# A change to a kernel

A Trainium2 kernel in raw Bass. Each change is traced through the code before it is run; then its result is given, and at the end why.

## The inputs

From the reference program:

~~~python
D_MODEL = 1024
BATCH = 1
SEQ = 2048
DEPTH = 1
D_MIX = D_MODEL
HEAD_DIM = 64
W_A = D_MIX // 4
W_B = D_MIX // 4
W_C = D_MIX - W_A - W_B
N_HEADS_A = W_A // HEAD_DIM
N_Q_HEADS = W_C // HEAD_DIM
GQA_GROUP = 4
N_KV_HEADS = N_Q_HEADS // GQA_GROUP
KV_W = N_KV_HEADS * HEAD_DIM
CHUNK = 128
CONV_WIDTH = 31
CONV_PAD = CONV_WIDTH // 2
WINDOW = 128
BLOCK = 128
N_BUCKETS = 32
MAX_DISTANCE = 128
LN_EPS = 1e-5
NEG_INF = -1e30
DEEPNORM_ALPHA = (2 * DEPTH) ** 0.25
DEEPNORM_BETA = (8 * DEPTH) ** -0.25
SPLITS = (W_A, W_A, W_A,
          W_B, W_B, W_B,
          W_C, KV_W, KV_W, W_C)
D_IN = 3 * W_A + 3 * W_B + 2 * W_C + 2 * KV_W
ATTN_WIDTH = 3 * D_MODEL // 4
N_ATTN_HEADS = ATTN_WIDTH // HEAD_DIM
CONV_WIDTH_2 = D_MODEL - ATTN_WIDTH
MIX_WIDTH = ATTN_WIDTH + CONV_WIDTH_2
IN_WIDTH = 4 * ATTN_WIDTH + 4 * CONV_WIDTH_2
CONV_K = 3
DILATED_PATTERNS = ((128, 1), (512, 4), (2048, 16))
ROPE_THETA = 10000.0
NORM_EPS = 1e-6
_drawn_inputs = setup_inputs
def setup_inputs(seed=0):
    out = dict(first_inputs(seed))
    for name, value in second_inputs(seed + 1).items():
        if name != "x":
            out[name + "_2"] = value
    return out
def setup_inputs(seed=0):
    import zlib
    import numpy as np
    out = dict(_drawn_inputs(seed))
    spreads = {}
    factors = {'gmlp_ln_g': 7.308,
     'gmlp_ln_b': 8.0,
     'b_spatial': 3.601,
     'conv_b': 8.0,
     'conv_ln_g': 6.17,
     'conv_ln_b': 8.0,
     'attn_sink': 64.0,
     'rel_bias': 3.238,
     'norm_pre_g_2': 3.735,
     'norm_post_g_2': 46.444}
    for name, (base, spread) in spreads.items():
        noise = np.random.default_rng([zlib.crc32(name.encode()), seed]).standard_normal(out[name].shape)
        drawn = base * np.exp(spread * noise) if base else spread * noise
        out[name] = __import__('jax').numpy.asarray(drawn.astype(out[name].dtype))
    for name, factor in factors.items():
        out[name] = (out[name] * factor).astype(out[name].dtype)
    return out
~~~

## The kernel

This version passes the check below. Parts that the changes do not touch are left out, as marked.

~~~python
import concourse.bass as bass
from concourse import mybir
F32 = mybir.dt.float32
FR = mybir.dt.float32r
FH = mybir.dt.float16
BF = mybir.dt.bfloat16
ALU = mybir.AluOpType
ACT = mybir.ActivationFunctionType
S, D = 2048, 1024
NT = S // 128
NEG = -1e30
LN_EPS = 1e-5
RMS_EPS = 1e-6
DEEPNORM = 2 ** 0.25
PATTERNS = (1, 4, 16)
PSCALE = 1024.0
# ... lines 17 to 36 left out
        for sem, n in flat(after):
# ... lines 38 to 40 left out
    def do(self, fn, *after, sem=None, by=1):
        self.wait(*after)
        ins = fn(self.eng)
        if sem is None:
            return None
        ins.then_inc(sem.h, by)
        return sem.bump(by)
class Ring:
    def __init__(self, bufs, sems=None):
        self.bufs, self.sems = bufs, sems
        self.free = [[] for _ in bufs]
        self.i = -1
    def take(self):
        self.i = (self.i + 1) % len(self.bufs)
        free, self.free[self.i] = self.free[self.i], []
        return self.i, self.bufs[self.i], free
def two_block_program(nc, A, out, ctx, stack):
    pe, act, dve, pool, sp = (Queue(e) for e in (nc.tensor, nc.scalar, nc.vector, nc.gpsimd, nc.sync))
    queues = (pe, act, dve, pool, sp)
    sems = []
# ... lines 61 to 70 left out
    d_st, d_ev, d_lo, d_mx, d_nm, d_pt, d_cv = (sem("dve_" + n) for n in ("st", "ev", "lo", "mx", "nm", "pt", "cv"))
    g_pw, g_w, g_el = (sem("pool_" + n) for n in ("pw", "w", "el"))
    m_first, m_const = sem("dma_first"), sem("dma_const")
    slot_sems = {}
    def slots(name, n):
        if name not in slot_sems:
            slot_sems[name] = [sem(f"dma_{name}{i}") for i in range(n)]
        return slot_sems[name]
# ... lines 79 to 85 left out
    def sb(name, shape, dt=F32, scope=ctx):
        return scope.enter_context(nc.sbuf_tensor(name, shape, dt))
# ... lines 88 to 92 left out
        def take(self):
            self.i = (self.i + 1) % len(self.ids)
            b = self.ids[self.i]
            free, bank_free[b] = bank_free[b], []
            return b, banks[b], free
# ... lines 98 to 132 left out
    class Norm:
# ... lines 134 to 142 left out
        def fetch(self, g):
            tiles = []
            for t in range(4):
                i, x, free = self.xs.take()
                r = (4 * g + t) * 128
                tiles.append((i, x, sp.do(lambda e: e.dma_start(x[:], self.src[r:r + 128, :]), free, sem=self.xs.sems[i], by=16)))
            self.fetched = tiles
        def scale(self, g):
            st, mv, rs = self.st, self.mv, self.rs
# ... lines 152 to 194 left out
    class Weights:
        def __init__(self, tag, scope, w, n=2, width=256):
# ... lines 197 to 200 left out
        def load(self, cols, fast=False):
            i, raw, free = self.raw.take()
            at = 0
            for c, n in cols:
                t = sp.do(lambda e, raw=raw, at=at, c=c, n=n: e.dma_start(raw[:, :, at:at + n], self.w[:, :, c:c + n]),
                          free, sem=self.raw.sems[i], by=16)
                at += n
            j, hb, hfree = self.hi.take()
            hi, lo = hb[:], self.lo[j][:]
            (q1_, s1_), (q2_, s2_) = ((act, a_hi), (dve, d_lo)) if fast else ((pool, g_w), (pool, g_w))
            t_h = q1_.do(lambda e: copy_hi(q1_)(e, hi, raw[:]), t, hfree, sem=s1_)
            t_l = q2_.do(lambda e: e.tensor_tensor(lo, raw[:], f(hi), ALU.subtract), t_h, hfree, sem=s2_)
            self.raw.free[i] = [t_l]
            return j, hi, lo, t_l
# ... lines 215 to 223 left out
    class Dense:
        def __init__(self, weights, xh, xl, bk):
            self.w, self.xh, self.xl, self.bk, self.loaded = weights, xh, xl, bk, []
        def load(self, chunk, fast=False):
            self.loaded.append((chunk, self.w.load(chunk[0], fast)))
# ... lines 229 to 255 left out
        def run(self, chunks, then=None):
            order = list(chunks) + ([then] if then else [])
            if not self.loaded:
                self.load(order[0])
            for n, c in enumerate(chunks):
                if n + 1 < len(order):
                    self.load(order[n + 1])
                chunk, w = self.loaded.pop(0)
                assert chunk is c
                for g in range(4):
                    self.group(chunk, w, g)
        def run_with_norm(self, norm, first, second, then):
            norm.scale(0)
            self.load(first, fast=True)
            for g in range(4):
                t = norm.turn(g, self.bk)
                if g == 0:
                    self.load(second, fast=True)
                if g < 3:
                    norm.fetch(g + 1)
                    norm.scale(g + 1)
# ... lines 277 to 283 stand in the diff
        return list(flat(x if isinstance(x, list) else [x]))
    class Stage:
        def __init__(self, tag, scope, n=3, t=2, halves=True):
            self.f = Ring([sb(f"{tag}s{i}", [128, 512], scope=scope) for i in range(n)], slots("sf", 4))
            halves = 2 if halves else 0
            self.h = Ring([sb(f"{tag}sh{i}", [128, 512], FR, scope=scope) for i in range(halves)], slots("sh", 2))
            self.l = Ring([sb(f"{tag}sl{i}", [128, 512], FR, scope=scope) for i in range(halves)], slots("sl", 2))
            self.t = Ring([sb(f"{tag}st{i}", [128, 512], scope=scope) for i in range(t)])
        def store(self, ring, i, buf, dst, src, after):
            t = sp.do(lambda e: e.dma_start(dst, src), after, sem=ring.sems[i], by=16)
# ... lines 294 to 304 left out
        def silu2(self, dst_of):
            def evacuate(bank, i, t):
                k, tb, tfree = self.t.take()
                t1 = act.do(lambda e: e.activation(tb[:], bank[:], ACT.Tanh, scale=0.5), t, tfree, sem=a_ev)
                j, buf, free = self.f.take()
                t2 = dve.do(lambda e: e.scalar_tensor_tensor(buf[:], tb[:], 1.0, bank[:], ALU.add, ALU.mult), t1, free, sem=d_ev)
                self.t.free[k] = [t2]
                dst, nat = dst_of(i)
                self.store(self.f, j, buf, dst, buf[:].rearrange("p (u c) -> p u c", u=2) if nat else buf[:], t2)
                return t2
            return evacuate
        def split(self, src, scale, t, hi_dst, lo_dst, shape=None):
# ... lines 317 to 319 left out
            t2 = dve.do(lambda e: e.scalar_tensor_tensor(lb[:], src, scale, f(hb[:]), ALU.mult, ALU.subtract), t1, lfree, sem=d_lo)
# ... lines 321 to 325 left out
    class Values:
        def __init__(self, tag, scope, tiles, heads, ones=False):
            self.nt, self.nh, self.ones = tiles, heads, ones
            self.o = Ring([sb(f"{tag}vo{i}", [128, tiles, heads, 194 if ones else 192], BF, scope=scope) for i in range(2)], slots("vo", 2))
            self.t_one = [pool.do(lambda e: e.memset(o[:, :, :, 64:66], 1.0), sem=g_el) for o in self.o.bufs] if ones else None
            self.r = Ring([sb(f"{tag}vr{i}", [128, 512], scope=scope) for i in range(2)])
        def split(self, bank, t, dst):
# ... lines 333 to 340 left out
            t2 = dve.do(lambda e: e.tensor_tensor(view(r[:]), view(bank[:]), part(0), ALU.subtract), t1, rfree, sem=d_lo)
            t3 = act.do(lambda e: e.activation(part(1), view(r[:]), ACT.Copy), t2, sem=a_hi)
            t4 = dve.do(lambda e: e.tensor_tensor(part(2), view(r[:]), part(1), ALU.subtract), t3, sem=d_lo)
# ... lines 344 to 347 left out
    ug = scratch("ug", [S, 256])
    yab = scratch("yab", [S, 512])
    sbg = scratch("sbg", [S, 256])
    scg = scratch("scg", [S, 512])
# ... lines 352 to 359 left out
    AU, AV, AG, BA, BB, BG, CQ, CK, CV, CG = 0, 256, 512, 768, 1024, 1280, 1536, 2048, 2176, 2304
    with stack() as sc:
# ... lines 362 to 365 left out
        mm = Dense(wts, xh, xl, bk)
# ... lines 367 to 371 left out
        with stack() as s2:
            stg = Stage("s0", s2, n=0, t=0)
# ... lines 374 to 380 left out
            def kv_evac(bank, i, t):
# ... lines 382 to 384 left out
                rows = slice(512 * (i - 4), 512 * (i - 4) + 512)
# ... lines 386 to 397 left out
        with stack() as s2:
            stg = Stage("s1", s2, halves=False)
# ... lines 400 to 403 left out
            def conv_chunk(c):
                state = {}
                def evacuate(bank, i, t):
# ... lines 407 to 411 left out
                        t1 = act.do(lambda e: e.activation(ain[:, cols], bank[:], ACT.Copy, scale=0.5), t, conv_state["free"], sem=a_ev)
# ... lines 413 to 416 left out
                    t2 = dve.do(lambda e: e.scalar_tensor_tensor(ain[:, cols], tb[:], 1.0, ain[:, cols], ALU.add, ALU.mult),
# ... lines 418 to 441 left out
            def bias_steps():
                ld = slots("ld", 8)
# ... lines 444 to 449 left out
                t4 = pe.do(lambda e: e.matmul(bank[0:8, :], relb[:], oneh[:], start=True, stop=True), bfree, t1, t2, sem=p_mm)
                t5 = dve.do(lambda e: e.tensor_tensor(mrow[:], bank[0:8, :], mrow[:], ALU.add), t4, t3, sem=d_ev)
                bank_free[b] = [t5]
                t6 = sp.do(lambda e: e.dma_start(toep, mrow[:]), t5, sem=ld[4], by=16)
                for h in range(8):
                    i, rev, free = brev.take()
                    src = bass.AP(toep.tensor, h * 512, [[1, 128], [1, 384]])
                    t7 = sp.do(lambda e: e.dma_start(rev[:], src), t6, free, sem=brev.sems[i], by=16)
# ... lines 458 to 464 left out
                    bout.free[j] = [sp.do(lambda e: e.dma_start(biasd[:, h, :], o[:]), t9, sem=bout.sems[j], by=16)]
# ... lines 466 to 473 left out
            def ug_chunk(c):
                def evacuate(bank, i, t):
# ... lines 476 to 483 left out
                    t2 = dve.do(lambda e: e.scalar_tensor_tensor(th, th, 1.0, view[:, :, 128:256], ALU.add, ALU.mult), t1, sem=d_ev)
                    t3 = dve.do(lambda e: e.scalar_tensor_tensor(o, th, 0.5, uu, ALU.mult, ALU.mult), t2, free, sem=d_ev)
                    stg.t.free[k] = [t3]
                    stg.store(stg.f, j, buf, ug[256 * i:256 * i + 256, 128 * c:128 * c + 128].rearrange("(u p) c -> p u c", p=128), o, t3)
# ... lines 488 to 490 left out
            av = [[(AV, 256)], "n", None]
            chunks = [conv0,
                      ([(CG, 256)], "n", with_late(stg.silu2(nat(scg, 0)))), ([(BG, 256)], "n", with_late(stg.silu2(nat(sbg, 0)))),
                      ([(BA + 128, 128), (BB + 128, 128)], "f", conv_chunk(1)),
                      ([(AU, 128), (AG, 128)], "n", with_late(ug_chunk(0))), ([(AU + 128, 128), (AG + 128, 128)], "n", with_late(ug_chunk(1)))]
            mm.run(chunks, av)
            some_late(99)
            phase_end()
        with stack() as s2:
# ... lines 500 to 508 stand in the diff
            rows_ = {n: sb("row" + n, [128, 256], scope=s2) for n in ("ag", "ab", "cg", "cb")}
            t_ws = sp.do(lambda e: e.dma_start(ws[:], A["w_spatial"][0].rearrange("h i j -> i h j")), sem=ld[0], by=16)
            for n, a in (("ag", "gmlp_ln_g"), ("ab", "gmlp_ln_b"), ("cg", "conv_ln_g"), ("cb", "conv_ln_b")):
                t_rows = sp.do(lambda e: e.dma_start(rows_[n][:], A[a][0].partition_broadcast(128)), sem=ld[1], by=16)
# ... lines 513 to 515 left out
                    try:
                        next(task)
                    except StopIteration:
                        tasks.remove(task)
            def with_tasks(evacuate, start=None):
# ... lines 521 to 527 stand in the diff
            def moments(src, after):
                k, (st, mv, rs), free = small.take()
                for u in range(2):
                    t = dve.do(lambda e: e.bn_stats(st[:, u, :], src[:, u, :]), after, free, sem=d_st)
                for u in range(2):
                    t = dve.do(lambda e: e.bn_aggr(mv[:, u, :], st[:, u, :]), t, sem=d_st)
                return k, mv, rs, rsqrt(rs[:, :, 0], mv[:, :, 1], LN_EPS, t)
            def normalise(dst, src, m, after):
                k, mv, rs, t_r = m
                for u in range(2):
                    t = dve.do(lambda e: e.tensor_scalar(dst[:, u, :], src[:, u, :], mv[:, u, 0:1], rs[:, u, :], ALU.subtract, ALU.mult),
                               t_r, after, sem=d_ev)
                small.free[k] = [t]
                return t
            def affine(v, gain, shift, after):
                wide = [128, 2, 256]
                t = pool.do(lambda e: e.tensor_tensor(v[:], v[:], rows_[gain][:].unsqueeze(1).to_broadcast(wide), ALU.mult), after, t_rows, sem=g_el)
                return pool.do(lambda e: e.tensor_tensor(v[:], v[:], rows_[shift][:].unsqueeze(1).to_broadcast(wide), ALU.add), t, sem=g_el)
            def spatial_weights():
                yield
                b, bank, bfree = mm.bk.take()
                pe.wait(bfree, t_ws)
                for h in range(4):
                    t = pe.do(lambda e: e.transpose(bank[:, 128 * h:128 * h + 128], ws[:, h, :], ident[:]), sem=p_tr if h == 3 else None)
                wflat = wsh[:].rearrange("p h i -> p (h i)")
                t1 = act.do(lambda e: e.activation(wflat, bank[:], ACT.Copy), t, sem=a_hi)
                t2 = dve.do(lambda e: e.tensor_tensor(wsl[:].rearrange("p h i -> p (h i)"), bank[:], f(wflat), ALU.subtract), t1, sem=d_lo)
# ... lines 555 to 568 stand in the diff
                yield
                b, bank, bfree = mm.bk.take()
                pe.wait(bfree, t_l, spatial_w)
                for h in range(4):
                    hs = slice(64 * h, 64 * h + 64)
                    t = products(bank[:, 128 * h:128 * h + 128], lambda _: (wsh[:, h, :], wsl[:, h, :]), lambda _: (vh[:, :, hs], vl[:, :, hs]), 1, p_mm)
                spatial_free[:] = [t]
                for h in range(4):
                    hs = slice(64 * h, 64 * h + 64)
                    t2 = dve.do(lambda e: e.scalar_tensor_tensor(
# ... lines 579 to 591 stand in the diff
                for q in range(4):
                    u, c = q // 2, q % 2
                    t = pe.do(lambda e: e.transpose(bank[:, 128 * q:128 * q + 128], y[:, c, 128 * u:128 * u + 128], ident[:]), sem=p_tr if q == 3 else None)
# ... lines 595 to 601 stand in the diff
                yield
                l, tb, tfree = stg.t.take()
                th = tb[:].rearrange("p (u c) -> p u c", u=2)
                t = act.do(lambda e: e.activation(th, v[:], ACT.Tanh, scale=0.5), t, tfree, sem=a_ev)
# ... lines 606 to 613 stand in the diff
                tasks.append(spatial(i, k, v, t1))
# ... lines 615 to 623 stand in the diff
    with stack() as s1:
        Y = sb("Y", [128, NT, 512], scope=s1)
        wo_hi, wo_lo = (sb("wo" + n, [128, 8, D], FR, scope=s1) for n in "hl")
        class OutWeights:
            def __init__(self, tag, scope, w, width, bufs, now=True):
                self.width, self.n = width, D // width
                self.w = w.rearrange("(t p) n -> p t n", p=128)
                self.raw = Ring([sb(f"{tag}R{i}", [128, 8, width], scope=scope) for i in range(bufs)], slots("ow", 4))
                self.loaded, self.bufs = [], bufs
                if now:
                    self.load_next(True)
            def load_next(self, ok):
                if ok:
                    for _ in range(self.bufs):
                        self.load()
            def load(self):
                c = len(self.loaded)
                if c < self.n:
                    i, r, free = self.raw.take()
                    cs = slice(self.width * c, self.width * c + self.width)
                    self.loaded.append((i, r, cs, sp.do(lambda e: e.dma_start(r[:], self.w[:, :, cs]), free, sem=self.raw.sems[i], by=16)))
            def split(self, hi, lo, qh_, qh_sem, ql_, ql_sem):
                self.hi, self.lo, done = hi, lo, []
                for c in range(self.n):
                    i, r, cs, t = self.loaded[c]
                    t1 = qh_.do(lambda e: copy_hi(qh_)(e, self.hi[:, :, cs], r[:]), t, sem=qh_sem)
                    done.append(ql_.do(lambda e: e.tensor_tensor(self.lo[:, :, cs], r[:], f(self.hi[:, :, cs]), ALU.subtract), t1, sem=ql_sem))
# ... lines 651 to 654 left out
        with stack() as sc:
            bias = sb("bias", [128, 8, 384], scope=sc)
            kT = [sb(f"kT{n}", [128, S], FR, scope=sc) for n in ("A", "B", "l")]
# ... lines 658 to 691 left out
            def scores(n, h, qs):
# ... lines 693 to 703 left out
                m_ = qs["mx"]
# ... lines 705 to 710 left out
            def exps(u):
                w, h, qs, (i, sm) = u["w"], u["h"], u["qs"], u["sm"]
                m_ = qs["mx"]
                k, pb, pfree = pr.take()
                t = act.do(lambda e: e.activation(
                    pb[:, 0:w], sm[:, 0:w], ACT.Exp, bias=m_[:, 0, h:h + 1], scale=-1.0, accum_out=m_[:, 2, h:h + 1]),
                    u["t_sm"], pfree, qs["mxfree"], sem=a_ex)
                smr.free[i] = [t]
                u["p"], u["t_p"] = (k, pb), t
                if h == 7:
                    qs["t_ex"] = t
                    t1 = dve.do(lambda e: e.tensor_tensor(m_[:, 3, :], sink[:], m_[:, 0, :], ALU.add), u["t_sm"], sem=d_nm)
                    qs["t_sink"] = act.do(lambda e: e.activation(m_[:, 4, :], m_[:, 3, :], ACT.Exp), t1, sem=a_ev)
            def turn1(u):
# ... lines 725 to 732 left out
                u["t_h"] = act.do(lambda e: e.activation(ph[:, 0:w], bank[:, 0:w], ACT.Copy, scale=PSCALE), t, pfree, sem=a_pt)
# ... lines 734 to 740 left out
            def gather(u):
# ... lines 742 to 746 left out
                pe.wait(u["t_h"], u["t_l"], t_v[0:(u["t0"] + u["nk"] + 3) // 4], qs["obank"][2])
# ... lines 748 to 754 left out
                pth.free[i] = [t]
                if h == 7:
                    finish(u["n"], t, qs)
            def finish(n, t, qs):
# ... lines 759 to 772 stand in the diff
                flight.insert(0, scores(*new) if new else None)
                old = flight[4] if len(flight) > 4 else None
                if old:
                    turn1(old)
# ... lines 777 to 784 left out
            for n in range(NT):
# ... lines 786 to 789 left out
                mi, m_, mfree = mx.take()
                gi = gring.take()
                t_gate = sp.do(lambda e, n=n, g=gi[1]: e.dma_start(g[:], scg[128 * n:128 * n + 128, :]), gi[2], sem=gring.sems[gi[0]], by=16)
                qs = {"buf": qbuf[1], "t": qbuf[2], "mx": m_, "mxi": mi, "mxfree": mfree, "gate": gi, "t_gate": t_gate}
# ... lines 794 to 796 left out
                if n % 4 == 3:
                    qring.free[qbuf[0]] = [qs["last"]]
            for _ in range(6):
                step(None)
            phase_end()
        with stack() as sc:
            yin = Ring([sb(f"yin{i}", [128, 512], scope=sc) for i in range(3)], slots("yin", 3))
            yt = Ring([[sb(f"yt{n}{i}", [128, 8, 128], FR, scope=sc) for n in "hl"] for i in range(3)])
            bc = {n: sb("bc" + n, [128, D], scope=sc) for n in ("g", "b", "pg", "pb")}
            xr = Ring([sb(f"xr{i}", [128, D], scope=sc) for i in range(5)], slots("xr", 5))
            xo = slots("xo", 5)
# ... lines 808 to 817 stand in the diff
                t_y = sp.do(lambda e: e.dma_start(yb[:], yab[128 * s_:128 * s_ + 128, :]), free, sem=yin.sems[i], by=16)
                k, xb, xfree = xr.take()
                t_x = sp.do(lambda e: e.dma_start(xb[:], x[128 * s_:128 * s_ + 128, :]), xfree, sem=xr.sems[k], by=16)
                return {"s": s_, "y": (i, yb, t_y), "x": (k, xb), "t_x": t_x}
            def residual(u):
                s_, (k, xb) = u["s"], u["x"]
                t = dve.do(lambda e: e.tensor_scalar(xb[:], xb[:], mu_in[:, s_:s_ + 1], rs_in[:, s_:s_ + 1], ALU.subtract, ALU.mult), u["t_x"], sem=d_ev)
                t = pool.do(lambda e: e.tensor_tensor(xb[:], xb[:], bc["g"][:], ALU.mult), t, t_g, sem=g_el)
                u["t_x"] = pool.do(lambda e: e.tensor_tensor(xb[:], xb[:], bc["b"][:], ALU.add), t, sem=g_el)
            def turn(u):
                i, yb, t_y = u["y"]
                j, (yh, yl), free = yt.take()
                for half in range(2):
# ... lines 831 to 838 left out
                    t2 = dve.do(lambda e: e.tensor_tensor(yl[:, ks, :], flat_bank, f(yh[:, ks, :]), ALU.subtract), t1, free, sem=d_lo)
# ... lines 840 to 843 left out
            def project(u):
                (j, yh, yl), (k, xb) = u["yt"], u["x"]
                pe.wait(u["t_yt"])
                for h in range(2):
# ... lines 848 to 851 left out
                    t_z = dve.do(lambda e: e.tensor_tensor(xb[:, cs], bank[:], xb[:, cs], ALU.add), t, u["t_x"], sem=d_ev)
                    bank_free[b] = [t_z]
                    t_s = dve.do(lambda e: e.bn_stats(st[:, k, 6 * h:6 * h + 6], xb[:, cs]), t_z, sem=d_st)
                yt.free[j] = [t]
                t_a = dve.do(lambda e: e.bn_aggr(mv[:, k, :], st[:, k, :]), t_s, sem=d_st)
                u["t_r"] = rsqrt(rs[:, k:k + 1], mv[:, k, 1:2], LN_EPS, t_a)
            def finish1(u):
                s_, (k, xb) = u["s"], u["x"]
                t = dve.do(lambda e: e.tensor_scalar(xb[:], xb[:], mv[:, k, 0:1], rs[:, k:k + 1], ALU.subtract, ALU.mult), u["t_r"], sem=d_ev)
# ... lines 861 to 867 stand in the diff
            for n in range(NT):
                if n + 1 < NT:
                    turn(row[n + 1])
                if n > 0:
                    finish1(row[n - 1])
                if n + 2 < NT:
                    residual(row[n + 2])
                project(row[n])
                if n + 3 < NT:
                    row.append(fetch(n + 3))
            finish1(row[-1])
# ... lines 879 to 889 left out
    with stack() as sc:
# ... lines 891 to 893 left out
        mm = Dense(wts, xh, xl, Banks([0, 1, 2, 3, 4, 5]))
# ... lines 895 to 907 left out
        with stack() as s2:
            stg = Stage("s2", s2, n=0)
# ... lines 910 to 918 left out
            def rope_flush():
                while rope_todo:
# ... lines 921 to 924 left out
                    t3 = dve.do(lambda e: e.tensor_tensor(tb[:], rbank[:], sinT[:, c:c + 512], ALU.mult), t2, tfree, t_cs, sem=d_ev)
                    bank_free[rb] = [t3]
                    t4 = dve.do(lambda e: e.tensor_tensor(qb[:], qb[:], cosT[:, c:c + 512], ALU.mult), t2, t_cs, sem=d_ev)
                    t5 = dve.do(lambda e: e.tensor_tensor(qb[:], qb[:], tb[:], ALU.add), t3, t4, sem=d_ev)
# ... lines 929 to 949 left out
        with stack() as s2:
            stg = Stage("s3", s2)
# ... lines 952 to 956 left out
            def hc_chunk(c):
                state = {}
                def evacuate(bank, i, t):
# ... lines 960 to 963 left out
                        state[i] = act.do(lambda e: e.activation(uin[:, cols], bank[:], ACT.Copy), t, cs["free"], sem=a_ev)
                        return state[i]
                    t2 = dve.do(lambda e: e.tensor_tensor(uin[:, cols], bank[:], uin[:, cols], ALU.mult), t, state[i - 4], sem=d_cv)
                    if i == 7:
                        t3 = dve.do(lambda e: e.tensor_scalar(acc[:], uin[:, 0:S], cw2[:, c, 0:1], None, ALU.mult), t2, state["z"], sem=d_cv)
                        for m in range(1, 3):
                            t3 = dve.do(lambda e, m=m: e.scalar_tensor_tensor(acc[:], uin[:, m:m + S], cw2[:, c, m:m + 1], acc[:], ALU.mult, ALU.add),
# ... lines 971 to 975 left out
            def bg_chunk(c):
                state = {}
                def evacuate(bank, i, t):
# ... lines 979 to 985 left out
                    t2 = dve.do(lambda e: e.scalar_tensor_tensor(tb[:], tb[:], 1.0, bank[:], ALU.add, ALU.mult), t1, sem=d_cv)
                    t3 = dve.do(lambda e: e.scalar_tensor_tensor(tb[:], tb[:], 0.5, acc[:, cols], ALU.mult, ALU.mult), t2, state[i - 4], sem=d_cv)
                    t4 = stg.split(tb[:], 1.0, t3, c2h[128 * c:128 * c + 128, cols], c2l[128 * c:128 * c + 128, cols])
# ... lines 989 to 999 left out
    wp = OutWeights("wp", late_scope, A["w_out_2"], 256, 2, now=False)
    PW = 132
    kept = Ring([sb(f"kept{i}", [128, NT, PW], scope=late_scope) for i in range(2)])
# ... lines 1003 to 1006 left out
    combining = []
    y2_done = {}
    def combine(j, quarter, ki, own, t_own, final, delay, q_, q_sem, q_dma):
        for _ in range(delay):
            yield
        i, c, free = cm.take()
        rows, tiles = slice(512 * quarter, 512 * quarter + 512), slice(4 * quarter, 4 * quarter + 4)
        for n in range(2):
            t_c = sp.do(lambda e: e.dma_start(c[:, :, n, :], part[n][j][rows, :].rearrange("(t p) c -> p t c", p=128)),
                        free, pair_done[j], sem=cm.sems[i], by=16)
        k, g, gfree = gt.take()
        t_g = sp.do(lambda e: e.dma_start(g[:], sg2[rows, 128 * j:128 * j + 128].rearrange("(t p) c -> p t c", p=128)),
                    gfree, sem=gt.sems[k], by=16)
        w, (ce, cd), wfree = weights_ring.take()
        src = [own[:, tiles, :], c[:, :, 0, :], c[:, :, 1, :]]
# ... lines 1022 to 1044 stand in the diff
        t = q_.do(lambda e: e.tensor_tensor(N[0], N[0], N[1], ALU.add), tm, sem=q_sem)
        t = q_.do(lambda e: e.tensor_tensor(N[0], N[0], N[2], ALU.add), t, sem=q_sem)
        gv = g[:].rearrange("p t (h c) -> p t h c", h=2)
        t = q_.do(lambda e: e.tensor_tensor(gv, N[0], gv, ALU.mult), t, t_g, sem=q_sem)
        cm.free[i], weights_ring.free[w] = [t], [t]
        if final:
            kept.free[ki] = [t]
        gt.free[k] = [q_dma.do(lambda e: e.dma_start(y2[rows, 128 * j:128 * j + 128].rearrange("(t p) c -> p t c", p=128), g[:]),
                            t, sem=slots("yp" if q_dma is pool else "yo", 2)[k], by=16)]
        y2_done[j, quarter] = gt.free[k]
    def combine_on(most=4):
        for task in combining[:most]:
            try:
                next(task)
            except StopIteration:
                combining.remove(task)
    with stack() as sc:
# ... lines 1062 to 1070 left out
        def load_pair(j, parts=1):
            i, buf, free = qk.take()
            pair = {"i": i, "buf": buf, "t": [], "parts": parts}
            for c in range(parts):
                cols = slice(S // parts * c, S // parts * c + S // parts)
                sm_ = qk.sems[i] if parts == 1 else slots("qk0", parts)[c]
                for hh in range(2):
                    rows, own = slice(128 * j + 64 * hh, 128 * j + 64 * hh + 64), slice(64 * hh, 64 * hh + 64)
                    for r in range(2):
                        half = slice(64 * r, 64 * r + 64)
                        sp.do(lambda e: e.dma_start(f(buf[hh][half, cols]), (q2h, q2l)[hh ^ r][rows, cols]), free, sem=sm_, by=16)
                        yield pair
                        sp.do(lambda e: e.dma_start(f(buf[2 + hh][half, cols]), k2h[rows, cols]), sem=sm_, by=16)
                        yield pair
                    t = sp.do(lambda e: e.dma_start(f(buf[4 + hh][own, cols]), k2l[rows, cols]), sem=sm_, by=16)
# ... lines 1086 to 1105 left out
        def scores2(un):
# ... lines 1107 to 1122 left out
            if d == 1:
                if g == 0:
                    o["kept"] = kept.take()
                row, rfree = o["kept"][1][:, g, :], o["kept"][2]
            else:
                if g % 4 == 0:
                    o["ob"].append(ob.take())
                row, rfree = o["ob"][-1][1][:, g % 4, :], o["ob"][-1][2]
# ... lines 1131 to 1137 left out
        def exps2(u):
            i, sm = u["sm"]
            k, pb, pfree = pr.take()
            w, row = u["w"], u["row"]
            for hh in range(2):
                t = act.do(lambda e: e.activation(pb[:, hh, 0:w], sm[:, hh, 0:w], ACT.Exp, bias=row[:, 130 + hh:131 + hh], scale=-1.0),
                           u["t_sm"], pfree, sem=a_ex)
            smr.free[i] = [t]
            u["p"], u["t_p"] = (k, pb), t
        def turn2(u):
            nk, w = u["nk"], u["w"]
            k, pb = u["p"]
# ... lines 1150 to 1157 left out
            u["t_h"] = act.do(lambda e: e.activation(ph[:, 0:2 * w], bank[:, 0:2 * w], ACT.Copy, scale=PSCALE), t, pfree, sem=a_pt)
# ... lines 1159 to 1165 left out
        def gather2(u):
# ... lines 1167 to 1184 left out
            if g % 2 == 1:
                if d == 1:
                    rows, rfree = o["kept"][1][:, g - 1:g + 1, 0:130], o["kept"][2]
                else:
                    rows, rfree = o["ob"][g // 4][1][:, g % 4 - 1:g % 4 + 1, 0:130], o["ob"][g // 4][2]
                t5 = dve.do(lambda e: e.tensor_copy(rows, bank[:, 0:260].rearrange("p (g c) -> p g c", g=2)), t, rfree, sem=d_ev)
                bank_free[bnk] = [t5]
            if g % 4 == 3 and d > 1:
                x = part[PATTERNS.index(d) - 1][j]
                dst = (x.rearrange("(b p r) c -> r p b c", p=128, r=4)[g // 4] if d == 4 else
                       x.rearrange("(p r) c -> p r c", r=16)[:, g - 3:g + 1, :])
                k, buf, _ = o["ob"][g // 4]
                ob.free[k] = [sp.do(lambda e: e.dma_start(dst, buf[:]), t5, u["t_sm"], sem=ob.sems[k], by=16)]
                pair_done[j].append(ob.free[k])
            if g == 15:
# ... lines 1200 to 1210 stand in the diff
            flight.insert(0, scores2(new) if new else None)
            old = flight[4] if len(flight) > 4 else None
            if old:
                turn2(old)
            if len(flight) > 1 and flight[1]:
                exps2(flight[1])
            if old:
                rest2(old)
            if len(flight) > 6:
# ... lines 1220 to 1226 stand in the diff
            pair = next(loading)
        val, next_pair = load_values(0, 1), None
        for _ in loading:
            pass
        for n, (j, d) in enumerate(units):
            o = {"ob": []}
# ... lines 1233 to 1244 stand in the diff
            if d == 16 and j + 1 < 6:
                assert next(loading, None) is None
# ... lines 1247 to 1252 stand in the diff
        combine_on(2)
        wp_split = wp.split(wp_hi, wp_lo, act, a_hi, dve, d_lo)
        for _ in range(2):
            next(wp_split)
        yn = Ring([sb(f"yn{i}", [128, 768], scope=sc) for i in range(3)], slots("yn", 3))
        yt2 = Ring([[sb(f"y2t{n}{i}", [128, 8, 128], FR, scope=sc) for n in "hl"] for i in range(3)], slots("y2", 3))
        pg = sb("pg2", [128, D], scope=sc)
        xr = Ring([sb(f"x2r{i}", [128, D], scope=sc) for i in range(3)], slots("xr", 5))
        yo_ = Ring([sb(f"yo{i}", [128, D], scope=sc) for i in range(3)], slots("out", 3))
        sq = sb("sq", [128, 512], scope=sc)
        ss_ = sb("ss", [128, 3, 4], scope=sc)
        t_pg = sp.do(lambda e: e.dma_start(pg[:], A["norm_post_g_2"].partition_broadcast(128)), sem=ld[0], by=16)
        tbk, mbk = Banks([0, 1, 2, 3]), Banks([4, 5, 6, 7])
        def fetch2(s_):
            while (5, s_ // 4) not in y2_done:
                combine_on(2)
            rows = slice(128 * s_, 128 * s_ + 128)
            i, yb, free = yn.take()
            t_y = sp.do(lambda e: e.dma_start(yb[:], y2[rows, :]), free, y2_done[5, s_ // 4], sem=yn.sems[i], by=16)
            j, (yh, yl), yfree = yt2.take()
            for dst, src in ((yh, c2h), (yl, c2l)):
                t_c = sp.do(lambda e: e.dma_start(f(dst[:, 6:8, :]), src[:, rows].rearrange("(c p) s -> p c s", p=128)), yfree, sem=yt2.sems[j], by=16)
            k, xb, xfree = xr.take()
            t_x = sp.do(lambda e: e.dma_start(xb[:], x1[rows, :]), xfree, sem=xr.sems[k], by=16)
            return {"rows": rows, "y": (i, yb, t_y), "yt": (j, yh, yl), "yfree": yfree, "t_c": t_c, "x": (k, xb, t_x)}
        def turn_out(u):
            (i, yb, t_y), (j, yh, yl) = u["y"], u["yt"]
            for k0, n in ((0, 4), (4, 2)):
# ... lines 1281 to 1287 left out
                t2 = dve.do(lambda e: e.tensor_tensor(yl[:, ks, :], view, f(yh[:, ks, :]), ALU.subtract), t1, u["yfree"], sem=d_lo)
# ... lines 1289 to 1292 left out
        def project2(u):
# ... lines 1294 to 1306 left out
            t1 = dve.do(lambda e: e.tensor_tensor(ss_[:, o_, 2:3], ss_[:, o_, 0:1], ss_[:, o_, 1:2], ALU.add), t_q, ofree, sem=d_st)
# ... lines 1308 to 1310 left out
        def finish2(u):
            o_, ybuf, ofree, bks, t_r = u["out"]
            k, xb, t_x = u["x"]
            for b, bank, cs_ in bks:
                t2 = dve.do(lambda e: e.scalar_tensor_tensor(
                    ybuf[:, cs_], bank[:], ss_[:, o_, 3:4], pg[:, cs_], ALU.mult, ALU.mult), t_r, t_pg, ofree, sem=d_ev)
                bank_free[b] = [t2]
            t3 = pool.do(lambda e: e.tensor_tensor(ybuf[:], ybuf[:], xb[:], ALU.add), t2, t_x, sem=g_el)
            xr.free[k] = [t3]
            yo_.free[o_] = [sp.do(lambda e: e.dma_start(out[0, u["rows"], :], ybuf[:]), t3, sem=yo_.sems[o_], by=16)]
        row = [fetch2(0)]
        for _ in wp_split:
# ... lines 1323 to 1381 left out
~~~

## The check

Each version is built for the chip and then run in the instruction-level simulator with its race detector on. The run must end, and the outputs must be finite and agree with the reference within bounds. A version can fail by a data race, a semaphore race, a deadlock, NaN or inf, wrong values, a read of memory that it has not written, or a refusal by the build. The simulator fills memory that was never written with NaN and refuses most reads of bytes that still belong to an earlier tile.

## Change 1, to the kernel above

~~~diff
--- before.py
+++ after.py
@@ -277,7 +277,7 @@
                 if g > 0:
                     self.group(*self.loaded[1], g - 1)
                 self.group(*self.loaded[0], g, t)
-            self.load(then)
+            self.load(then, fast=True)
             self.group(*self.loaded[1], 3)
             self.loaded = self.loaded[2:]
     def flat_list(x):
@@ -500,9 +500,11 @@
             stg = Stage("s5", s2, n=2, halves=False)
             ld = slots("ld", 8)
             vbuf = Ring([sb(f"mv{i}", [128, 2, 256], scope=s2) for i in range(3)])
+            cbuf = Ring([sb("mc", [128, 2, 256], scope=s2)])
             vh, vl = sb("mvh", [128, 2, 256], FR, scope=s2), sb("mvl", [128, 2, 256], FR, scope=s2)
-            gate = Ring([sb(f"mg{i}", [128, 2, 256], scope=s2) for i in range(3)], slots("mg", 3))
-            ycol = Ring([sb(f"my{i}", [128, 2, 256], scope=s2) for i in range(2)], slots("my", 2))
+            sgate = Ring([sb("mu", [128, 2, 256], scope=s2)], slots("mu", 1))
+            cgate = Ring([sb(f"mg{i}", [128, 2, 256], scope=s2) for i in range(2)], slots("mg", 2))
+            ycol = Ring([sb(f"my{i}", [128, 2, 256], scope=s2) for i in range(1)], slots("my", 1))
             small = Ring([[sb(f"m{n}{i}", [128, 2, w], scope=s2) for n, w in (("st", 6), ("mv", 2), ("rs", 1))] for i in range(4)])
             ws = sb("ws", [128, 4, 128], scope=s2)
             wsh, wsl = sb("wsh", [128, 4, 128], FR, scope=s2), sb("wsl", [128, 4, 128], FR, scope=s2)
@@ -521,7 +523,7 @@
                 def both(bank, i, t):
                     tasks_on()
                     r = evacuate(bank, i, t)
-                    if start:
+                    if start and start(i):
                         tasks.append(start(i))
                     return r
                 return both
@@ -555,14 +557,14 @@
                 bank_free[b] = [t2]
                 spatial_w.append(t2)
             def spatial(i, k, v, t_v):
-                n, g, gfree = gate.take()
                 rows = slice(256 * i, 256 * i + 256)
-                t_g = sp.do(lambda e: e.dma_start(g[:], ug[rows, :].rearrange("(u p) c -> p u c", p=128)), gfree, sem=gate.sems[n], by=16)
                 m = moments(v, t_v)
                 yield
                 t = normalise(v, v, m, None)
                 t = affine(v, "ag", "ab", t)
                 yield
+                n, g, gfree = sgate.take()
+                t_g = sp.do(lambda e: e.dma_start(g[:], ug[rows, :].rearrange("(u p) c -> p u c", p=128)), gfree, sem=sgate.sems[n], by=16)
                 t_h = act.do(lambda e: e.activation(vh[:], v[:], ACT.Copy), t, spatial_free, sem=a_hi)
                 t_l = dve.do(lambda e: e.tensor_tensor(vl[:], v[:], f(vh[:]), ALU.subtract), t_h, spatial_free, sem=d_lo)
                 vbuf.free[k] = [t_l]
@@ -579,13 +581,13 @@
                         g[:, :, hs], bank[:, 128 * h:128 * h + 128].rearrange("p (u d) -> p u d", u=2), bs[:, h:h + 1], g[:, :, hs], ALU.add, ALU.mult),
                         t, t_g, sem=d_ev)
                 bank_free[b] = [t2]
-                gate.free[n] = [sp.do(lambda e: e.dma_start(yab[rows, 0:256].rearrange("(u p) c -> p u c", p=128), g[:]), t2, sem=gate.sems[n], by=16)]
+                sgate.free[n] = [sp.do(lambda e: e.dma_start(yab[rows, 0:256].rearrange("(u p) c -> p u c", p=128), g[:]), t2, sem=sgate.sems[n], by=16)]
             def conv_branch(i):
                 j, y, yfree = ycol.take()
                 rows = slice(256 * i, 256 * i + 256)
                 t_y = sp.do(lambda e: e.dma_start(y[:], ycv[:, rows].rearrange("(c p) s -> p c s", p=128)), yfree, sem=ycol.sems[j], by=16)
-                n, g, gfree = gate.take()
-                t_g = sp.do(lambda e: e.dma_start(g[:], sbg[rows, :].rearrange("(u p) c -> p u c", p=128)), gfree, sem=gate.sems[n], by=16)
+                n, g, gfree = cgate.take()
+                t_g = sp.do(lambda e: e.dma_start(g[:], sbg[rows, :].rearrange("(u p) c -> p u c", p=128)), gfree, sem=cgate.sems[n], by=16)
                 yield
                 b, bank, bfree = mm.bk.take()
                 pe.wait(bfree, t_y)
@@ -595,7 +597,7 @@
                 ycol.free[j] = [t]
                 view = bank[:].rearrange("p (u c) -> p u c", u=2)
                 m = moments(view, t)
-                k, v, vfree = vbuf.take()
+                k, v, vfree = cbuf.take()
                 t = normalise(v, view, m, vfree)
                 bank_free[b] = [t]
                 t = affine(v, "cg", "cb", t)
@@ -606,8 +608,8 @@
                 t1 = dve.do(lambda e: e.scalar_tensor_tensor(v[:], th, 1.0, v[:], ALU.add, ALU.mult), t, sem=d_ev)
                 stg.t.free[l] = [t1]
                 t1 = dve.do(lambda e: e.scalar_tensor_tensor(g[:], v[:], 0.25, g[:], ALU.mult, ALU.mult), t1, t_g, sem=d_ev)
-                vbuf.free[k] = [t1]
-                gate.free[n] = [sp.do(lambda e: e.dma_start(yab[rows, 256:512].rearrange("(u p) c -> p u c", p=128), g[:]), t1, sem=gate.sems[n], by=16)]
+                cbuf.free[k] = [t1]
+                cgate.free[n] = [sp.do(lambda e: e.dma_start(yab[rows, 256:512].rearrange("(u p) c -> p u c", p=128), g[:]), t1, sem=cgate.sems[n], by=16)]
             def av_evac(bank, i, t):
                 k, v, free = vbuf.take()
                 t1 = act.do(lambda e: e.activation(v[:].rearrange("p u c -> p (u c)"), bank[:], ACT.Gelu_apprx_tanh), t, free, sem=a_ev)
@@ -615,9 +617,9 @@
                 return t1
             def nat5(dst, c):
                 return lambda i: (stg.natural(dst, c, i), True)
-            av[2] = with_tasks(av_evac)
+            av[2] = with_tasks(av_evac, lambda i: conv_branch(i - 4) if i >= 4 else None)
             tasks.append(spatial_weights())
-            mm.run([av, ([(CG + 256, 256)], "n", with_tasks(stg.silu2(nat5(scg, 256)), conv_branch))])
+            mm.run([av, ([(CG + 256, 256)], "n", with_tasks(stg.silu2(nat5(scg, 256)), lambda i: conv_branch(i + 4) if i < 4 else None))])
             while tasks:
                 tasks_on()
             phase_end()
@@ -759,14 +761,14 @@
                 m_, b, bank = qs["mx"], *qs["obank"][:2]
                 t3 = dve.do(lambda e: e.tensor_tensor(m_[:, 2, :], m_[:, 2, :], m_[:, 4, :], ALU.add), qs["t_sink"], qs["t_ex"], sem=d_nm)
                 t4 = dve.do(lambda e: e.reciprocal(m_[:, 3, :], m_[:, 2, :]), t3, sem=d_nm)
+                t4 = dve.do(lambda e: e.tensor_scalar(m_[:, 3, :], m_[:, 3, :], 0.5 / PSCALE, None, ALU.mult), t4, sem=d_nm)
                 yv = Y[:, n, :].rearrange("p (h d) -> p h d", h=8)
                 t5 = dve.do(lambda e: e.tensor_tensor(yv, bank[:].rearrange("p (h d) -> p h d", h=8),
                                                       m_[:, 3, :].unsqueeze(2).to_broadcast([128, 8, 64]), ALU.mult), t4, t, sem=d_ev)
                 bank_free[b] = [t5]
                 mx.free[qs["mxi"]] = [t5]
                 i, g, gfree = qs["gate"]
-                t6 = dve.do(lambda e: e.scalar_tensor_tensor(Y[:, n, :], Y[:, n, :], 0.5 / PSCALE, g[:], ALU.mult, ALU.mult),
-                            t5, qs["t_gate"], sem=d_ev)
+                t6 = pool.do(lambda e: e.tensor_tensor(Y[:, n, :], Y[:, n, :], g[:], ALU.mult), t5, qs["t_gate"], sem=g_el)
                 gring.free[i] = [t6]
             flight = []
             def step(new):
@@ -808,10 +810,6 @@
             st = sb("stP", [128, 5, 12], scope=sc)
             mv = sb("mvP", [128, 5, 2], scope=sc)
             rs = sb("rsP", [128, 5], scope=sc)
-            for n, a in (("g", A["ln_in_g"]), ("b", A["ln_in_b"]), ("pg", A["post_ln_g"]), ("pb", A["post_ln_b"])):
-                t_bc = sp.do(lambda e: e.dma_start(bc[n][:], a.partition_broadcast(128)), sem=ld[0], by=16)
-            t_g = pool.do(lambda e: e.tensor_scalar(bc["g"][:], bc["g"][:], DEEPNORM, None, ALU.mult), t_bc, sem=g_el)
-            t_g = pool.do(lambda e: e.tensor_scalar(bc["b"][:], bc["b"][:], DEEPNORM, None, ALU.mult), t_bc, sem=g_el)
             tbk, mbk = Banks([0, 1, 2, 3]), Banks([4, 5, 6, 7])
             def fetch(s_):
                 i, yb, free = yin.take()
@@ -861,7 +859,12 @@
                 t = pool.do(lambda e: e.tensor_tensor(xb[:], xb[:], bc["pg"][:], ALU.mult), t, sem=g_el)
                 t = pool.do(lambda e: e.tensor_tensor(xb[:], xb[:], bc["pb"][:], ALU.add), t, sem=g_el)
                 xr.free[k] = [sp.do(lambda e: e.dma_start(x1[128 * s_:128 * s_ + 128, :], xb[:]), t, sem=xo[k], by=16)]
-            row = [fetch(n) for n in range(3)]
+            row = [fetch(0)]
+            for n, a in (("g", A["ln_in_g"]), ("b", A["ln_in_b"]), ("pg", A["post_ln_g"]), ("pb", A["post_ln_b"])):
+                t_bc = sp.do(lambda e: e.dma_start(bc[n][:], a.partition_broadcast(128)), sem=ld[0], by=16)
+            t_g = pool.do(lambda e: e.tensor_scalar(bc["g"][:], bc["g"][:], DEEPNORM, None, ALU.mult), t_bc, sem=g_el)
+            t_g = pool.do(lambda e: e.tensor_scalar(bc["b"][:], bc["b"][:], DEEPNORM, None, ALU.mult), t_bc, sem=g_el)
+            row += [fetch(1), fetch(2)]
             residual(row[0])
             residual(row[1])
             turn(row[0])
@@ -1022,23 +1025,25 @@
         m = [x[:, :, 130:132] for x in src]
         heads = [x[:, :, 0:130].rearrange("p t (h c) -> p t h c", h=2) for x in src]
         M, E = ce[:, 3], [ce[:, n] for n in range(3)]
-        for _ in range(5 if q_ is pool else 3):
+        for _ in range(4 if q_ is pool else 3):
             yield
         t = dve.do(lambda e: e.tensor_tensor(M, m[0], m[1], ALU.min), t_c, t_own, wfree, sem=d_st)
         t = dve.do(lambda e: e.tensor_tensor(M, M, m[2], ALU.min), t, sem=d_st)
         for n in range(3):
-            t1 = dve.do(lambda e: e.tensor_tensor(E[n], M, m[n], ALU.subtract), t, sem=d_st)
+            t1 = q_.do(lambda e: e.tensor_tensor(E[n], M, m[n], ALU.subtract), t, sem=q_sem)
         yield
         t = act.do(lambda e: e.activation(ce[:, 0:3], ce[:, 0:3], ACT.Exp), t1, sem=a_ev)
         yield
         for n in range(3):
-            t1 = dve.do(lambda e: e.tensor_tensor(cd[:, n], E[n], heads[n][:, :, :, 64], ALU.mult), t, sem=d_st)
-        t = dve.do(lambda e: e.tensor_tensor(M, cd[:, 0], cd[:, 1], ALU.add), t1, sem=d_st)
-        t = dve.do(lambda e: e.tensor_tensor(M, M, cd[:, 2], ALU.add), t, sem=d_st)
+            t1 = q_.do(lambda e: e.tensor_tensor(cd[:, n], E[n], heads[n][:, :, :, 64], ALU.mult), t, sem=q_sem)
+        t = q_.do(lambda e: e.tensor_tensor(M, cd[:, 0], cd[:, 1], ALU.add), t1, sem=q_sem)
+        t = q_.do(lambda e: e.tensor_tensor(M, M, cd[:, 2], ALU.add), t, sem=q_sem)
+        yield
         t = dve.do(lambda e: e.reciprocal(M, M), t, sem=d_st)
-        t = dve.do(lambda e: e.tensor_scalar(M, M, 0.5, None, ALU.mult), t, sem=d_st)
+        yield
+        t = q_.do(lambda e: e.tensor_scalar(M, M, 0.5, None, ALU.mult), t, sem=q_sem)
         for n in range(3):
-            t1 = dve.do(lambda e: e.tensor_tensor(cd[:, n], E[n], M, ALU.mult), t, sem=d_st)
+            t1 = q_.do(lambda e: e.tensor_tensor(cd[:, n], E[n], M, ALU.mult), t, sem=q_sem)
         yield
         N = [h[:, :, :, 0:64] for h in heads]
         tm = [q_.do(lambda e: e.tensor_tensor(N[n], N[n], cd[:, n].unsqueeze(3).to_broadcast([128, 4, 2, 64]), ALU.mult), t1, sem=q_sem) for n in range(3)]
@@ -1200,11 +1205,13 @@
                 vr.free[vi] = [t]
                 if d == 1:
                     owned[j] = (o["kept"][0], o["kept"][1], [t5, u["t_sm"]])
-                if d == 16:
+                if d == 16 and j < 5:
                     qk.free[pair["i"]] = [o["last_s"]]
-                    ki, own, t_own = owned[j]
                     for quarter in range(4):
-                        combining.append(combine(j, quarter, ki, own, t_own, quarter == 3, 9 * quarter if j < 5 else 0, *((pool, g_el, pool) if j < 5 else (dve, d_ev, sp))))
+                        combining.append(combine(j, quarter, *owned[j], quarter == 3, 9 * quarter, pool, g_el, pool))
+            if j == 5 and d == 1 and g % 4 == 3:
+                combining.append(combine(j, g // 4, o["kept"][0], o["kept"][1], [t5, u["t_sm"]], False, 0,
+                                         *((pool, g_el, pool) if g < 15 else (dve, d_ev, sp))))
         owned = {}
         flight = []
         def step2(new):
@@ -1220,7 +1227,7 @@
                 done = flight.pop()
                 if done:
                     gather2(done)
-        units = [(j, d) for j in range(6) for d in PATTERNS]
+        units = [(j, d) for j in range(6) for d in (PATTERNS if j < 5 else PATTERNS[::-1])]
         t_mask = sp.do(lambda e: e.dma_start(mask2[:], A["c_mask2"]), sem=ld[0], by=16)
         loading = load_pair(0, 4)
         for _ in range(10):
@@ -1233,12 +1240,12 @@
             nxt = None
             for g in range(16):
                 step2((j, d, g, pair, val, o))
-                combine_on()
+                combine_on(2 if (j, d) == (5, 1) else 4)
                 if g == 6 and n + 1 < len(units):
                     nxt = load_values(*units[n + 1])
                 if g == 7 and d == 1:
-                    wp.load_next(j == 5)
                     loading = load_pair(j + 1) if j + 1 < 6 else iter(())
+                wp.load_next((j, d, g) == (5, 4, 0))
                 if (g + 16 * PATTERNS.index(d) if d < 16 else 0) >= 8 and g % 2 == 0:
                     next_pair = next(loading, None) or next_pair
             val = nxt
@@ -1247,6 +1254,7 @@
                 pair = next_pair
         for _ in range(6):
             step2(None)
+            combine_on(2)
         phase_end()
     with stack() as sc:
         wp_hi, wp_lo = (sb("wp" + n, [128, 8, D], FR, scope=sc) for n in "hl")
~~~

### Trace

1. Hunks in order.
 - `run_with_norm`: the load of `then` moves from `pool`/`g_w` to `act`/`a_hi` and `dve`/`d_lo`.
 - Scope s5 buffers: three `gate` and two `ycol` become one `sgate` ("mu"), two `cgate` ("mg") and one `ycol`; one `cbuf` ("mc") is added.
 - `both`: tests `start(i)`.
 - `spatial`: takes `sgate` after its second yield.
 - `conv_branch`: uses `cgate`/`cbuf`, and starts during `av`.
 - `finish`: a new dve `tensor_scalar` on `m_[:, 3, :]`; the gate multiply goes to `pool`/`g_el`.
 - `bc` loads: placed after `fetch(0)`.
 - `combine`: most small ops move to `q_`, with different yields.
 - `gather2`: pair 5 combines per quarter.
 - Loop: pair 5 runs 16, 4, 1; `wp.load_next` and `combine_on` calls move.

2. Fast load of `then`. `hfree` and `free` come from the rings; `t_h` on act waits on `t` and `hfree`. dve waits on `t_h` and writes lo; the returned `t_l` therefore covers hi through dve's wait. `self.raw.free[i] = [t_l]` covers both readers of raw. At that point `group(*self.loaded[0], 3)` has been issued, so every wait names an instruction issued earlier. A wait cycle would need a wait on something issued later, and there is none.

3. `if start and start(i): tasks.append(start(i))`. Does the double call run the body twice? `conv_branch` is a generator function, so the first call only builds an object that is truthy and dropped. For `i < 4` in `av` the lambda gives None. `av` starts conv 0 to 3 at i = 4 to 7; the second chunk starts conv 4 to 7 at i = 0 to 3. All eight run once.

4. One-slot rings: `take` empties `free`, so a second take before the holder sets it would lose the wait. Let each evacuation be one tick: `tasks_on()` runs before the append. spatial(i) does part 1 at tick i+1, parts 2, 3, 4 at i+2, i+3, i+4. `sgate` is taken in part 3 and freed in part 4. At tick 4 spatial(0) runs part 4 and sets `sgate.free[0]`; then spatial(1), later in the list, takes it. Tick 8 does the same for spatial(4) and (5), and the drain loop keeps the stagger. The loop header of `tasks_on` is left out; the existing `spatial_free`, read in part 3 and set in part 4, needs the same order.

5. `vbuf`, three slots, now spatial only: spatial(0) frees slot 0 in part 3 at tick 3, just before `av_evac` for i = 3 takes slot 0. It holds for i = 7 and slot 1, freed by spatial(4) at tick 7.

6. conv(c), started after tick T-1: part 1 at T takes `ycol` and `cgate`; part 2 at T+1 frees `ycol` and takes `cbuf`; part 3 at T+2 frees `cbuf` and `cgate`. conv(1) takes `ycol` at T+1 after conv(0)'s part 2, and `cbuf` at T+2 after conv(0)'s part 3. conv(2) takes `cgate` slot 0 at T+2, after conv(0) set its store token. `cgate` load and store share `cgate.sems[n]`, but each load waits for the previous store, so no two are in flight; the same goes for `mu`.

7. Banks: one tick can take two, spatial part 4 and conv part 2. The old second chunk met that mix too, in two consecutive ticks: spatial(6) with conv(0), then spatial(7) with conv(1). Each part sets `bank_free` before it yields. The size of `mm.bk` is left out. `small` (four slots) sees two takes per tick and a spatial hold of one tick, so no wrap onto a holder. Space: eight 2 KiB tiles before, eight after. Inputs `ycv` and `sbg` come from the previous phase, before `phase_end()`.

8. `finish`. `t3` waits on `t_sink`, so act's read of `m_[:, 3, :]` precedes the reciprocal. The new op waits on `t4`, and the multiply by `bank` waits on its token. The factor 0.5/1024 is applied once. Is the pool op legal? `Y` and `g` are SBUF, and the Trainium skill's PSUM page bars GpSimd only from PSUM. It waits on `t5` and `t_gate`; `gring.free` holds its `g_el` token. `Y`'s later reader lies beyond `phase_end()`, whose body is left out.

9. `bc`. `residual` closes over `t_g` and `bc`, `finish1` over `bc`, and both are first called after the moved loads. `t_bc` is the count of the last of the four `bc` loads on `ld[0]`, awaited in full; pool waits on it before any `pg`/`pb` use. Explicit `fetch(1), fetch(2)` do not use the clobbered `n`.

10. `combine` ops. dve writes M after `t_c`, `t_own`, `wfree`. Pool writes E after dve's token, which carries those waits. act's Exp waits on the third pool token. The cd products wait on Exp; the sums wait on `t1` and then `t`, which the Trainium skill's GPSIMD page demands only for partitions of another core, and a wait is there anyway. M is rewritten after the E subtractions, ordered through Exp. The reciprocal on dve waits on `q_sem`; the 0.5 scaling waits on `d_st`. `g_el` is bumped by pool and `d_ev` by dve, never mixed, as `(pool, g_el, pool)` and `(dve, d_ev, sp)` pair them. All operands are SBUF.

11. Rings of `combine`. A pool task now frees nine yields after its take, and delays are 9 apart, so quarter q frees in the tick in which q+1 takes, earlier in the list. Pair 4's combines begin near tick 6 of (5, 16); the last ends near tick 44, that is g = 12 of (5, 1). When `combine_on(2)` starts at tick 32, quarters 0 and 1 are gone and at most two remain. Later tasks start only as front ones leave, so two are active, as with the old tail that ran `combine_on(2)`. (5, 3) starts only after (5, 1) leaves, so slot reuse stays in order.

12. Pair 5. At gather of (5, 1, g = 3), all gathers of d = 16 and 4 have run, so `pair_done[5]` holds eight stores. `t5` exists, since 3 is odd, and covers tiles 2 and 3, with tiles 0 and 1 earlier on the same counter. Tiles 4 upward, still being written, are other bytes than `own[:, tiles, :]`. `kept.take()` for j = 5 gets slot 1, freed by pair 3's last quarter long before. `final` False leaves `kept.free` unset, with no later take.

13. Does `fetch2` read columns of j < 5 in time, given that it waits only on `y2_done[5, q]`? With two `gt` slots, as `slots(..., 2)[k]` implies, the sp load of (5, 0) waited on the store of (4, 2), and that of (5, 1) on (4, 3); earlier stores were waited on sooner. For quarter 3, (5, 1)'s load precedes on sp. The lists in `y2_done` are replaced, not mutated, by `take`.

14. Loop ends. At (5, 4) `next(loading, None)` is None, so `next_pair` stays. `iter(())` is set at (5, 1). `wp.load_next` is true once, at (5, 4, 0), before the split. `qk.free` unset for j = 5 has no taker. `load_values` receives each new unit. How `scores2` waits on `pair["t"]` when a pair is first used at d = 16 is in left-out lines; no guess.

15. No printed line shows a fault. The riskiest new access is the single `sgate` slot, closed by `sgate.free[n] = [...]` being set in spatial part 4 earlier in the tick than the next take. Next comes the reversed pair 5, closed by `pair_done[j]` being complete before the first quarter. Residual doubt lies in the unseen `scores2` wait and `tasks_on`. The forecast is that it passes.

Verdict before the run: it passes the check (chance of passing: 82 in 100).

### Result

The version passed the check.

## Why change 1 passed

A near version failed with a data race:

~~~text
RaceCondition: Single-core race (core 0)
WRITE(mv1) without proper synchronization with prior op READ(mv1) which is DVE instruction #318, but this WRITE is only synchronized with DVE instructions through #317.
Prior Instruction I-5097 : DVE BNStats wait:S[dve_ev]>=83 out=[dt.float32@mst2_set:[[12, 128], [1, 6]]] in=[dt.float32@mv1_set:[[512, 128], [1, 256]]]  update:S[dve_st]++1
Current Instruction I-5245 : ACT Activation out=[dt.float32@mv1_set:[[512, 128], [1, 512]]] in=[dt.float32@bank5_set:[[512, 128], [1, 512]], 0, 1, 0] func=ActivationFunctionType.Gelu_apprx_tanh  update:S[act_ev]++1
~~~

From that version to this one (the hunks that bear on the fault; 4 others are left out):

~~~diff
--- before.py
+++ after.py
@@ -500,7 +500,9 @@
             stg = Stage("s5", s2, n=2, halves=False)
             ld = slots("ld", 8)
-            vbuf = Ring([sb(f"mv{i}", [128, 2, 256], scope=s2) for i in range(4)])
+            vbuf = Ring([sb(f"mv{i}", [128, 2, 256], scope=s2) for i in range(3)])
+            cbuf = Ring([sb("mc", [128, 2, 256], scope=s2)])
             vh, vl = sb("mvh", [128, 2, 256], FR, scope=s2), sb("mvl", [128, 2, 256], FR, scope=s2)
-            gate = Ring([sb(f"mg{i}", [128, 2, 256], scope=s2) for i in range(3)], slots("mg", 3))
+            sgate = Ring([sb("mu", [128, 2, 256], scope=s2)], slots("mu", 1))
+            cgate = Ring([sb(f"mg{i}", [128, 2, 256], scope=s2) for i in range(2)], slots("mg", 2))
             ycol = Ring([sb(f"my{i}", [128, 2, 256], scope=s2) for i in range(1)], slots("my", 1))
             small = Ring([[sb(f"m{n}{i}", [128, 2, w], scope=s2) for n, w in (("st", 6), ("mv", 2), ("rs", 1))] for i in range(4)])
@@ -596,5 +598,5 @@
                 view = bank[:].rearrange("p (u c) -> p u c", u=2)
                 m = moments(view, t)
-                k, v, vfree = vbuf.take()
+                k, v, vfree = cbuf.take()
                 t = normalise(v, view, m, vfree)
                 bank_free[b] = [t]
@@ -607,6 +609,6 @@
                 stg.t.free[l] = [t1]
                 t1 = dve.do(lambda e: e.scalar_tensor_tensor(g[:], v[:], 0.25, g[:], ALU.mult, ALU.mult), t1, t_g, sem=d_ev)
-                vbuf.free[k] = [t1]
-                gate.free[n] = [sp.do(lambda e: e.dma_start(yab[rows, 256:512].rearrange("(u p) c -> p u c", p=128), g[:]), t1, sem=gate.sems[n], by=16)]
+                cbuf.free[k] = [t1]
+                cgate.free[n] = [sp.do(lambda e: e.dma_start(yab[rows, 256:512].rearrange("(u p) c -> p u c", p=128), g[:]), t1, sem=cgate.sems[n], by=16)]
             def av_evac(bank, i, t):
                 k, v, free = vbuf.take()
~~~

The place that could most easily have broken is the `vbuf` ring. `take` empties the slot's `free` list, so a take before the holder sets `free` gets no wait at all.

In the near version `conv_branch` also took from a four-slot `vbuf`. Counting one evacuation as one tick, av 4 and 5 take slots 0 and 1; conv(0) takes slot 2 and av 6 slot 3 at tick 6. At tick 7 conv(1) takes slot 0, so av 7 gets slot 1, which spatial(5) holds until its third part at tick 8. Hence the Gelu writes `mv1` with no order after spatial(5)'s `BNStats`, the pair the message names; the tick count is from the code (task order in the left-out header is assumed).

Here `cbuf = Ring([sb("mc", ...)])` and `k, v, vfree = cbuf.take()` keep convs out of `vbuf`. With three slots, av i meets spatial(i-3), whose third part ran earlier in the same tick and set `vbuf.free[k] = [t_l]`. `cbuf` is freed at part 3 by `cbuf.free[k] = [t1]`, before the next conv's part 2 takes it. The deciding rule comes from the code: a slot's `free` must be set, in issue order, before its next take.

On a chip. No chip run of this version is shown, and a pass in the simulator leaves that open.

The trace in hindsight. The forecast was right. Step 5 decided it: `vbuf` is spatial only, and slot 0 is freed at tick 3 and slot 1 at tick 7, each just before its retake; both recount correctly. Step 6 closes `cbuf`.

Step 11 is false in "near tick 44, that is g = 12": the gather falls at tick 5 of (5, 16), the last quarter needs 27 + 9 yields and so 37 calls, ending at tick 41, g = 9. Its conclusion stands.

Step 4 leaned on the unseen `tasks_on` header, step 7 on the size of `mm.bk`, step 13 on a `gt` of two slots, step 14 on the left-out `scores2` wait. The pass shows no race from these in the simulator.

To carry over. When a generator task begins to share a ring with another user, tabulate takes and frees tick by tick: a slot retaken before its holder has set `free` carries no wait, however many slots the ring has.
